# A change to a kernel

A Trainium2 kernel in raw Bass. Each change is traced through the code before it is run; then its result is given, and at the end why.

## The inputs

From the reference program:

~~~python
D_MODEL = 1024
BATCH = 1
SEQ = 256
DEPTH = 2
CHUNK = 64
N_META = 16
N_MIXERS = 2
EPS = 1e-6
GLA_HEADS = 4
GLA_KEY = D_MODEL // 2
GLA_DK = GLA_KEY // GLA_HEADS
GLA_DV = D_MODEL // GLA_HEADS
GLA_GATE_RANK = 16
GLA_TAU = 16.0
GLA_IN = 2 * GLA_KEY + 2 * D_MODEL
ATT_HEADS = 8
ATT_HEAD_DIM = D_MODEL // ATT_HEADS
KV_LATENT = 256
IDX_HEADS = 8
IDX_DIM = 64
TOPK_MAX = 256
Q_BLOCK = 128
DSA_IN = ATT_HEADS * ATT_HEAD_DIM + KV_LATENT + IDX_HEADS * IDX_DIM + IDX_DIM + IDX_HEADS
REL_BUCKETS = 32
REL_MAX_DIST = 128
D_FF = -(-(8 * D_MODEL) // (3 * 256)) * 256
N_GLA = (DEPTH + 1) // 2
N_DSA = DEPTH // 2
PAD = Q_BLOCK - N_META
N_A_LAYERS = DEPTH // 2
N_B_LAYERS = DEPTH - N_A_LAYERS
RMS_EPS = 1e-6
GN_EPS = 1e-5
ROPE_THETA = 10000.0
MASK_VALUE = -1e30
RET_HEADS = 4
RET_QK_DIM = D_MODEL // RET_HEADS
RET_V_DIM = 2 * D_MODEL // RET_HEADS
RET_IN = 2 * RET_HEADS * RET_QK_DIM + 2 * RET_HEADS * RET_V_DIM
MLA_HEADS = 8
MLA_NOPE = 128
MLA_ROPE = 64
def setup_inputs(seed=0):
    out = dict(first_inputs(seed))
    for name, value in second_inputs(seed + 1).items():
        if name != "x":
            out[name + "_2"] = value
    return out
def setup_inputs(seed=0):
    import zlib
    import numpy as np
    out = dict(_drawn_inputs(seed))
    spreads = {}
    factors = {'dsa_g_kv': 3.716,
     'norm_mix_g_2': 4.569,
     'norm_ffn_g_2': 4.986,
     'ret_gn_g_2': 8.0,
     'mla_norm_kv_g_2': 8.0,
     'mla_kv_a_norm_g_2': 8.0,
     'mla_q_a_norm_g_2': 8.0,
     'final_g_2': 2.783}
    for name, (base, spread) in spreads.items():
        noise = np.random.default_rng([zlib.crc32(name.encode()), seed]).standard_normal(out[name].shape)
        drawn = base * np.exp(spread * noise) if base else spread * noise
        out[name] = __import__('jax').numpy.asarray(drawn.astype(out[name].dtype))
    for name, factor in factors.items():
        out[name] = (out[name] * factor).astype(out[name].dtype)
    return out
~~~

## The kernel

This version passes the check below. Parts that the changes do not touch are left out, as marked.

~~~python
from contextlib import ExitStack
import numpy as np
import concourse.bass as bass
from concourse import mybir
F32 = mybir.dt.float32
F32R = mybir.dt.float32r
ALU = mybir.AluOpType
ACT = mybir.ActivationFunctionType
AX = mybir.AxisListType.X
P = 128
T = 272
NM = 16
# ... lines 13 to 20 left out
NRAW = 3
# ... lines 22 to 35 left out
C_ID, C_COSR, C_SINR, C_COSM, C_SINM, C_SCAN, C_END = 0, 128, 400, 672, 944, 1216, 1488
# ... lines 37 to 42 left out
    def wait_ge(self, sem, v):
        if v > self.top.get(sem.name, 0):
            self.top[sem.name] = v
            self.e.wait_ge(sem, v)
# ... lines 47 to 49 left out
        self.at, self.by, self.value, self.filled = {}, [], [], {}
        self.count, self.next = dict.fromkeys(sems, 0), dict.fromkeys(sems, 0)
    def take(self, w, key, by, steps=1):
# ... lines 53 to 56 left out
        self.at[key] = n
# ... lines 58 to 60 left out
    def bank(self, key):
        return self.banks[self.at[key] % 4]
    def full(self, key):
        return self.s_full, self.filled[key]
# ... lines 65 to 67 left out
    def empties(self, key, by):
        n = self.at[key]
        self.next[by] += 1
        assert self.by[n] == by and self.value[n] == self.next[by], key
        return self.sems[by]
# ... lines 73 to 76 left out
def build(nc, A, out):
    ctx = ExitStack()
    with ctx:
# ... lines 80 to 94 left out
        eps6, eps5, one, spare = (small[:, i:i + 1] for i in range(4))
# ... lines 96 to 106 left out
        ident = cst[:, C_ID:C_ID + P]
# ... lines 108 to 156 left out
        d_pt = [ar(5, P) for _ in range(2)]
        d_q = [ar(TQ) for _ in range(3)]
        d_stat = ar(4, 16)
        d_wT = d_pt[0].rearrange("p a b -> p (a b)")[:, 0:TQ]
# ... lines 161 to 183 left out
        pt = ar(10, P)
        m_pt = [pt[:, 5 * j:5 * j + 5, :] for j in range(2)]
        m_cq = ar(6, TQ)
        m_stat = ar(4, 16)
        KEYS = (slice(0, NKEY[0]), slice(NKEY[0], NE))
# ... lines 189 to 194 left out
        for name, n in ROWS:
            src = A[name]
            src = src.rearrange("a (k n) -> (a k) n" if len(src.shape) == 2 else "(k n) -> k n", n=P)
            rows.append((gcol[name], n, src))
        slabs = []
        def wslab(W, r0, kc, c0, cols=256):
            src = W[r0 * P:(r0 + kc) * P, c0:c0 + cols].rearrange("(k p) n -> p k n", p=P)
# ... lines 202 to 205 left out
            slabs.append(([(view, src)], units))
# ... lines 207 to 211 left out
        def head_slab(W):
            def view(r):
                return r[:, 0:2048].rearrange("p (a d) -> p a d", a=16)
            src = W.rearrange("h (c p) d -> p (h c) d", p=P)
            slabs.append(([(view, src)],
                          [(lambda r, j=j: view(r)[:, 8 * j:8 * j + 8, :], 8) for j in range(2)]))
        def kvb_slab(W, c0):
            def view(r):
                return r[:, 0:2048].rearrange("p (k n) -> p k n", k=4)
            src = W[:, c0:c0 + 512].rearrange("(k p) n -> p k n", p=P)
            slabs.append(([(view, src)],
# ... lines 223 to 323 left out
        def pieces(u):
            s, view, kc = units[u]
            src = view(raw[s % NRAW])
            if kc == "pad":
                return [(src, slice(0, src.shape[2]))]
            if kc == "heads":
                return [(src[:, g], slice(32 * g, 32 * g + 32)) for g in range(4)]
            return [(src, slice(0, P))]
# ... lines 332 to 335 left out
        aux = Banks(psum[4:8], s_ax, {"D": sem("s_aux_dve"), "A": sem("s_aux_act"), "d": s_dyl, "m": s_myl})
# ... lines 337 to 350 left out
        (s_dhot, s_dzero, s_bd, s_bias, s_dki, s_dcs, s_dinv, s_dc, s_dch, s_dcl, s_acc, s_best, s_mask,
         s_bm, s_dmax, s_dexp, s_drc, s_dp, s_dyh) = (
            sem(n) for n in ("s_dhot", "s_dzero", "s_bd", "s_bias", "s_dki", "s_dcs", "s_dinv", "s_dc", "s_dch", "s_dcl",
# ... lines 354 to 360 left out
        (s_mzero, s_xkh, s_xkl, s_mcs, s_kr, s_km, s_ckss, s_ckinv, s_ckn, s_xch, s_xcl, s_cqss, s_cqinv, s_cqn, s_xqh,
         s_xql, s_qr, s_mmax, s_mrc, s_mp, s_myh) = (
            sem(n) for n in ("s_mzero", "s_xkh", "s_xkl", "s_mcs", "s_kr", "s_km", "s_ckss", "s_ckinv", "s_ckn", "s_xch",
                             "s_xcl", "s_cqss", "s_cqinv", "s_cqn", "s_xqh", "s_xql", "s_qr", "s_mmax", "s_mrc", "s_mp", "s_myh"))
        s_hg, s_fac, s_out, s_qs = (sem(n) for n in ("s_hg", "s_fac", "s_out", "s_qs"))
# ... lines 366 to 380 left out
        def _(e):
# ... lines 382 to 440 left out
                    for q, k in enumerate(ks):
                        hi, lo = unit_hi(u + q), unit_lo(u + q)
                        w.wait_ge(s_hi, u + q + 1)
                        w.wait_ge(s_lo, u + q + 1)
                        w.wait_ge(x.s_hi, k + 1)
                        w.wait_ge(x.s_lo, k + 1)
                        e.matmul(ps, hi[:, j, :], x.hi[:, k, NM:T], start=(k == 0 and j % 2 == 0), stop=False)
                        e.matmul(ps, hi[:, j, :], x.lo[:, k, NM:T], start=False, stop=False)
                        i = e.matmul(ps, lo[:, j, :], x.hi[:, k, NM:T], start=False,
                                     stop=(k == KC - 1 and j % 2 == 1))
                    if j == KC - 1 or (ks[-1] == KC - 1 and j % 2 == 1):
                        i.then_inc(s_mm, 1)
                        n_mm += 1
                        lin.filled[(stage, "sum", j // 2)] = n_mm
                unit_end.extend([n_mm] * len(ks))
            def small(key, by):
                return aux.take(w, key, by)
            def done(i, key):
                nonlocal n_ax
                i.then_inc(s_ax, 1)
                n_ax += 1
                aux.filled[key] = n_ax
            def total(key, by, s_sum, v, buf, n):
                ps = small(key, by)
                w.wait_ge(s_const, 4)
                w.wait_ge(s_sum, v)
                done(e.matmul(ps[:, 0:n], ones[:, :], buf[:, 0:n], start=True, stop=True), key)
# ... lines 468 to 474 stand in the diff
                x = norm_x(2 * f + 1)
                together([(f, "g", 0), (f, "g", 1)], x, n0, T, lambda: total(
                    ("n", 2 * f + 1), "A", s_ssq[2 * f + 1], 13, ssq[0], T - n0), f in PAIRED)
                for j in range(FC // 2):
                    for c in range(4):
                        key = (f, "gu"[c // 2], 2 * j + c % 2)
                        if j or c >= 2:
                            chunk(key, "D", x, n0, T, 0, None, f in PAIRED)
                        between(4 * j + c)
                wide(f, ffn_y(f), n0, 3)
            ps = small("gain0", "D")
            w.wait_ge(s_id, 16)
            w.wait_ge(s_row0, 16)
            done(e.transpose(ps[:, 0:16], grow[0:16, :], ident[0:16, 0:16]), "gain0")
            for b, (s_in, v) in enumerate(((s_x[0], 16), (s_meta, 16), (s_x[1], 16))):
                w.wait_ge(s_in, v)
                if b == 1:
                    w.wait_ge(s_mz, 1)
                for k in range(KC):
                    ring = lin if k < 4 else aux
                    key = ("x", k)
                    ps = ring.take(w, key, "A" if k < 2 else "D") if b == 0 else ring.bank(key)
                    n = (1, 0, 2)[b]
                    i = e.transpose(ps[:, n * P:(n + 1) * P], g_stage[:, n, k * P:(k + 1) * P], ident)
                    if b == 2 and k < 4:
                        i.then_inc(s_mm, 1)
                        n_mm += 1
# ... lines 502 to 542 left out
            done(e.transpose(ps[:, 0:P], grow[:, :], ident), "gain1")
# ... lines 544 to 568 left out
                    a = t - 8
                    ps = small(("b", a), "A")
                    w.wait_ge(s_dhot, 32)
                    done(e.matmul(ps[0:8, 0:T], d_rb, d_hot[:, a, :], start=True, stop=True), ("b", a))
            ffn(0, 0, bias_rows)
            x = norm_x(2)
            def index_head(hd):
                c, m = hd // 2, hd % 2
                w.wait_ge(*lin.emptied(("di", c)))
                w.wait_ge(*lin.emptied("dki"))
                ps = small(("dI", hd), "A")
                for b in range(2):
                    i = e.matmul(ps[:, KEYS[b]], d_qi[:, c, b * P:(b + 1) * P], d_kim[:, m, 0:NKEY[b]], start=True,
                                 stop=True)
                done(i, ("dI", hd))
            def dsa_v(c):
                to_tokens(("dv", c), tmp[c % 6], *lin.emptied(("dv", c)))
            def dsa_logits(hd):
                w.wait_ge(*lin.emptied(("dq", hd)))
                ps = small(("dL", hd), "D")
                for b in range(2):
                    i = e.matmul(ps[:, KEYS[b]], d_q[hd % 3][:, b * P:(b + 1) * P], d_KT[:, hd, 0:NKEY[b]], start=True,
                                 stop=True)
                done(i, ("dL", hd))
            def weights_turned(stage, hd, E, s_p):
                Eb = [E[:, KEYS[b]] for b in range(2)]
                for b in range(2):
# ... lines 596 to 602 stand in the diff
                key = (stage + "V", hd)
                ps = small(key, stage)
                for b in range(2):
                    w.wait_ge(*aux.emptied((stage + "P", hd, b)))
                w.wait_ge(*aux.emptied((stage + "v", hd)))
                for b in range(2):
                    for g in range(b + 2):
                        i = e.matmul(ps[:, b * P:(b + 1) * P], vt[:, g, hd * P:(hd + 1) * P], pt[:, 2 * b + g, :],
                                     start=(g == 0), stop=(g == b + 1))
                done(i, key)
            together(["dki", ("dc", 0)], x, 0, T, lambda: total(("n", 2), "A", s_ssq[2], 13, ssq[0], T))
            chunk(("dc", 1), "D", x, 0, T)
            ps = small("dw8", "D")
            w.wait_ge(s_dki, 1)
            for b in range(2):
                i = e.transpose(ps[:, b * P:(b + 1) * P], d_wT[:, b * P:(b + 1) * P], ident)
            done(i, "dw8")
            for c in range(4):
                chunk(("di", c), "D", x, NM, T)
                if c >= 1:
                    index_head(2 * c - 2)
                    index_head(2 * c - 1)
                if c == 1:
                    total("dct", "A", s_dcs, 3, ssq[1], T)
            for hd in range(8):
                chunk(("dK", hd), "A", x_c, 0, T, 0, range(2 * (hd % 4), 2 * (hd % 4) + 2))
                if hd == 1:
# ... lines 630 to 636 left out
            for t in range(13):
# ... lines 638 to 643 left out
                if 0 <= t - 5 < 8:
                    attended("d", t - 5, d_vt, d_pt[(t - 5) % 2])
                if 0 <= t - 4 < 8:
                    weights_turned("d", t - 4, d_E[(t - 4) % 5], s_dp)
# ... lines 648 to 650 left out
            def new_meta(t):
                if t >= 8 and t % 2 == 0 and t < 24:
# ... lines 653 to 655 left out
                    done(e.transpose(ps[:, 0:NM], r_stage[0:NM, k * P:(k + 1) * P], ident[0:NM, 0:NM]), ("meta", k))
# ... lines 657 to 753 left out
            for t in range(13):
# ... lines 755 to 758 left out
                if 0 <= t - 4 < 8:
                    attended("m", t - 4, m_vt, m_pt[(t - 4) % 2])
                if 0 <= t - 3 < 8:
                    weights_turned("m", t - 3, m_E[(t - 3) % 4], s_mp)
# ... lines 763 to 766 left out
            def turn(k):
                for b in range(2):
# ... lines 769 to 773 left out
                    i = e.transpose(outs[n][:, (k % 4) * P:(k % 4) * P + P], e_hg[:, k, b * P:(b + 1) * P], ident)
# ... lines 775 to 802 left out
        def _(e):
            w = Seen(e)
            u = 0
            def hi():
# ... lines 807 to 815 left out
                for a, cols in pieces(u):
                    i = e.activation(unit_hi(u)[:, :, cols], a, ACT.Copy)
                i.then_inc(s_hi, 1)
                u += 1
            def x_hi(i, k, n0, g, ready):
                w.wait_ge(*ready)
                e.activation(xh[:, k, n0:T], h[:, k, n0:T], ACT.Copy, scale=g).then_inc(s_xh[i], 1)
# ... lines 823 to 846 left out
            def to_tokens(key, dst, s_zero, v):
# ... lines 848 to 850 left out
                e.activation(dst[0:NM, 0, :], ps[0:NM, 0:P], ACT.Copy)
                e.activation(dst[:, 1:3, :], ps[:, P:3 * P].rearrange("p (a b) -> p a b", a=2), ACT.Copy).then_inc(
                    aux.empties(key, "A"), 1)
            def ffn(f, n0, between):
# ... lines 855 to 863 left out
                def y_hi(c):
                    w.wait_ge(s_prod, FC * f + c + 1)
                    e.activation(ah[:, c, n0:T], tmp[2 * c % 6][:, 0:n], ACT.Copy).then_inc(s_fh, 1)
# ... lines 867 to 893 left out
            def x_first(k):
                ring = lin if k < 4 else aux
                w.wait_ge(*ring.full(("x", k)))
                e.activation(xh[:, k, :], ring.bank(("x", k))[:, P - NM:3 * P], ACT.Copy,
                             scale=G(gcol["norm_mix"] + k)).then_inc(s_xh[0], 1)
            def h_first(k):
                w.wait_ge(s_xl[0], k + 1)
                e.activation(h[:, k, :], lin.bank(("x", k))[:, P - NM:3 * P], ACT.Copy).then_inc(
# ... lines 902 to 924 left out
            def gla_read(c):
                for v in range(2):
                    key = ("gO", c, v)
                    w.wait_ge(*aux.full(key))
                    e.activation(g_O[:, 2 * c + v, :], aux.bank(key)[:, 0:T], ACT.Copy).then_inc(aux.empties(key, "A"), 1)
            def gla_y_hi(k):
                w.wait_ge(s_gmul, k + 1)
                e.activation(ah[:, k, :], g_O[:, k, :], ACT.Copy).then_inc(s_gyh, 1)
# ... lines 933 to 980 left out
                if s == 15:
                    gla_y_hi(4)
                    gla_y_hi(5)
            gla_y_hi(6)
            gla_y_hi(7)
            wide("g", 1, 1, 0, lambda k: G(gcol["norm_ffn"] + k))
            def bias_rows(t):
                if t == 5:
                    w.wait_ge(s_gyl, 8)
                    e.dma_start(d_hot, A["c_hot"].rearrange("b (a n) -> b a n", a=2)).then_inc(s_dhot, 16)
                    e.dma_start(d_rb, A["rel_bias"]).then_inc(s_dhot, 16)
                if t in (9, 10):
                    a = t - 9
                    key = ("b", a)
                    w.wait_ge(*aux.full(key))
                    e.activation(d_brow[:, a * T:a * T + T], aux.bank(key)[0:8, 0:T], ACT.Copy).then_inc(
                        aux.empties(key, "A"), 1)
                if t == 11:
                    w.wait_ge(*aux.emptied(("b", 1)))
                    e.dma_start(biasd.rearrange("h (r n) -> h r n", r=NR)[:, :, 0:LB],
                                d_brow.unsqueeze(1).broadcast_to([8, NR, LB])).then_inc(s_bd, 16)
            ffn(0, 0, bias_rows)
            wide(0, 3, 2, 0, lambda k: G(gcol["norm_mix"] + 8 + k))
            def index_head(hd):
                key = ("dI", hd)
                w.wait_ge(*aux.full(key))
                if hd >= 3:
# ... lines 1008 to 1020 stand in the diff
                e.activation(ah[:, hd, NM:T], aux.bank(key)[:, 0:TQ], ACT.Copy).then_inc(signal, 1)
            def dsa_v(c):
                to_tokens(("dv", c), d_vt[:, :, c * P:(c + 1) * P], s_dzero, 2)
            hi()
            hi()
            root(("n", 2), float(D), eps6, rbc[:, :])
            hi()
            for c in range(4):
                hi()
                if c >= 2:
                    index_head(2 * c - 4)
                    index_head(2 * c - 3)
                if c == 2:
                    root("dct", 256.0, eps6, rst[0][:, :])
                    table(ACT.Exp)
                if c == 3:
                    for k in range(2):
                        w.wait_ge(s_dc, k + 1)
                        e.activation(ah[:, 8 + k, :], d_cf[:, k, :], ACT.Copy).then_inc(s_dch, 1)
            for hd in range(8):
                if hd % 4 == 0:
                    hi()
                if hd == 0:
                    index_head(4)
                    index_head(5)
                key = ("dK", hd)
                w.wait_ge(*lin.full(key))
                w.wait_ge(s_bd, 16)
                e.activation(d_KT[:, hd, :], lin.bank(key)[:, 0:T], ACT.Copy).then_inc(lin.empties(key, "A"), 1)
                if hd == 1:
                    index_head(6)
                if hd == 3:
                    index_head(7)
            for hd in range(8):
                if hd % 4 == 0:
                    hi()
                key = ("dv", hd)
                w.wait_ge(*lin.full(key))
                if hd >= 6:
                    w.wait_ge(*aux.full(("dv", hd - 6)))
                w.wait_ge(s_acc, 16)
                e.activation(tmp[hd % 6][:, :], lin.bank(key)[:, 0:T], ACT.Copy).then_inc(lin.empties(key, "A"), 1)
                if hd >= 1:
                    dsa_v(hd - 1)
            for t in range(14):
                if t < 13:
                    hi()
# ... lines 1068 to 1074 stand in the diff
                if 0 <= hd < 8:
                    for b in range(2):
                        Eb = d_E[hd % 5][:, KEYS[b]]
                        w.wait_ge(s_dmax, 3 * hd + 3)
                        e.activation(Eb, Eb, ACT.Exp, bias=d_stat[:, 1, 2 * hd + b:2 * hd + b + 1], scale=1.0,
                                     accum_out=d_stat[:, 2, 2 * hd + b:2 * hd + b + 1]).then_inc(s_dexp, 1)
            rows_h(s_dout, 3, lambda k: G(gcol["norm_ffn"] + 8 + k))
            def new_meta(t):
                if t == 5:
                    e.dma_start(r_stage[0:NM, :], A["meta_2"]).then_inc(s_rstage, 16)
                    for hd in range(2):
                        e.dma_start(r_dk[hd], A["c_dec"][:, hd * DW:(hd + 1) * DW]).then_inc(s_dk[hd], 16)
                if t >= 9 and t % 2 == 1 and t < 25:
                    k = (t - 9) // 2
                    key = ("meta", k)
                    w.wait_ge(*aux.full(key))
                    e.activation(h[:, k, 0:NM], aux.bank(key)[:, 0:NM], ACT.Copy).then_inc(aux.empties(key, "A"), 1)
            ffn(1, NM, new_meta)
            w.wait_ge(*lin.full((1, "u", FC - 1)))
            for k in range(KC):
                w.wait_ge(*aux.emptied(("meta", k)))
                e.activation(xh[:, k, 0:NM], h[:, k, 0:NM], ACT.Copy, scale=G(gcol["norm_mix_g_2"] + k)).then_inc(s_metah, 1)
            w.wait_ge(s_gx, 2)
            wide(1, 3, 4, NM, lambda k: gx[:, k:k + 1])
            def ret_v(c):
                to_tokens(("rv", c), r_vt[:, :, c * P:(c + 1) * P], s_rzero, 1)
            def ret_out(c):
                key = ("rO", c)
                w.wait_ge(*aux.full(key))
                e.activation(r_kq[:, OC[c], :], aux.bank(key)[:, 0:T], ACT.Copy).then_inc(aux.empties(key, "A"), 1)
            def ret_after(s):
                hd, r = s // 8 - 1, s % 8
                if 0 <= hd < 4:
# ... lines 1108 to 1113 left out
                    if r == 7:
# ... lines 1115 to 1117 left out
                        e.activation(tmp[0][:, :], aux.bank(key)[:, 0:T], ACT.Copy, scale=1.0 / 512.0).then_inc(
# ... lines 1119 to 1122 left out
            def ret_y_hi(c):
                w.wait_ge(s_rmul, c + 1)
                e.activation(ah[:, c, :], r_kq[:, OC[c], :], ACT.Copy).then_inc(s_ryh, 1)
# ... lines 1126 to 1157 left out
            def mla_v(c):
                to_tokens(("mv", c), m_vt[:, :, c * P:(c + 1) * P], s_mzero, 2)
            hi()
            w.wait_ge(*lin.full((2, "o", KC - 1)))
            for k in range(KC):
                w.wait_ge(*lin.emptied((2, "o", k)))
                e.activation(ah[:, k, :], h[:, k, :], ACT.Copy, scale=G(gcol["mla_norm_kv_g_2"] + k)).then_inc(s_xkh, 1)
# ... lines 1165 to 1169 left out
            for c in range(2, 6):
# ... lines 1171 to 1173 left out
                if c == 5:
                    for k in range(4):
                        w.wait_ge(s_ckn, k + 1)
                        e.activation(ah[:, 8 + k, :], m_ck[:, k, :], ACT.Copy).then_inc(s_xch, 1)
            for hd in range(8):
                hi()
                if hd == 4:
                    root("mqt", 768.0, eps6, rst[1][:, 0:TQ])
                    table(ACT.Exp)
                if hd == 5:
                    for k in range(6):
                        w.wait_ge(s_cqn, k + 1)
                        e.activation(ah[:, 12 + k, NM:T], m_cq[:, k, :], ACT.Copy).then_inc(s_xqh, 1)
                key = ("mK", hd)
                w.wait_ge(*lin.full(key))
                e.activation(m_KT[:, hd, :], lin.bank(key)[:, 0:T], ACT.Copy).then_inc(lin.empties(key, "A"), 1)
                hi()
                if hd >= 1:
                    mla_v(hd - 1)
                key = ("mv", hd)
                w.wait_ge(*lin.full(key))
                if hd >= 2:
                    w.wait_ge(*aux.full(("mv", hd - 2)))
                e.activation(tmp[4 + hd % 2][:, :], lin.bank(key)[:, 0:T], ACT.Copy).then_inc(lin.empties(key, "A"), 1)
            for a in range(2):
                hi()
                hi()
                if a == 0:
                    mla_v(7)
# ... lines 1203 to 1209 stand in the diff
                if 0 <= hd < 8:
                    key = ("mL", hd)
                    w.wait_ge(s_mmax, 5 * hd + 5)
                    if hd >= 4:
                        w.wait_ge(*aux.full(("mP", hd - 4, 1)))
                    for b in range(2):
                        i = e.activation(m_E[hd % 4][:, KEYS[b]], aux.bank(key)[:, KEYS[b]], ACT.Exp,
                                         bias=m_stat[:, 1, 2 * hd + b:2 * hd + b + 1], scale=192.0 ** -0.5,
                                         accum_out=m_stat[:, 2, 2 * hd + b:2 * hd + b + 1])
                    i.then_inc(aux.empties(key, "A"), 1)
                if t < 8:
                    key = ("mn", t)
                    w.wait_ge(*lin.full(key))
                    if t >= 3:
                        w.wait_ge(*aux.full(("mL", t - 3)))
                    e.activation(m_q[t % 3], lin.bank(key)[:, 0:TQ], ACT.Copy).then_inc(lin.empties(key, "A"), 1)
            rows_h(s_mout, 7, lambda k: G(gcol["norm_ffn_g_2"] + 8 + k))
            ffn(3, NM, lambda t: None)
            table(ACT.Sqrt)
            for j in range(4):
                for p in range(3):
                    for c in range(2):
                        hi()
                        if p == 2:
                            k = 2 * j + c
                            w.wait_ge(*lin.emptied((3, "o", k)))
                            e.activation(e_hg[:, k, :], h[:, k, NM:T], ACT.Copy, scale=G(gcol["final_g_2"] + k)).then_inc(
# ... lines 1237 to 1240 left out
            for b in range(2):
# ... lines 1242 to 1244 left out
                e.activation(e_res[:, b, :], aux.bank(key)[:, :], ACT.Copy, scale=e_fac[:, b:b + 1]).then_inc(
                    aux.empties(key, "A"), 1)
        @block.vector
        def _(e):
# ... lines 1249 to 1397 left out
            for g in range(3):
                e.tensor_scalar(g_diag[:, g * P:(g + 1) * P], ident, token[:, g:g + 1], None, ALU.mult).then_inc(s_diag, 1)
# ... lines 1400 to 1500 left out
                    w.wait_ge(s_gsilu, s - 13)
                scaled(("gv", s) if s < 8 else ("gr", s - 8), tmp[s % 6][:, :])
            gla_merge(7)
            for k in (6, 7):
                w.wait_ge(s_gyl, k)
                w.wait_ge(s_gyh, k + 1)
                e.tensor_tensor(al[:, k, :], g_O[:, k, :], ah[:, k, :].bitcast(F32), ALU.subtract).then_inc(s_gyl, 1)
            wide("g", 1, 1, 0, 0, 0, lambda k: G(gcol["norm_ffn"] + k))
            ffn(0, 0, lambda t: None)
            wide(0, 3, 2, 0, 0, 0, lambda k: G(gcol["norm_mix"] + 8 + k))
            def index_head(hd):
                nonlocal n_acc
                w.wait_ge(*aux.emptied(("dI", hd)))
                for b in range(2):
                    t, acc = d_relu[hd % 3][:, KEYS[b]], d_acc[:, KEYS[b]]
                    if hd == 0:
                        w.wait_ge(*aux.emptied("dw8"))
                        e.tensor_scalar(acc, t, d_w8[:, b, 0:1], None, ALU.mult).then_inc(s_acc, 1)
                    else:
                        w.wait_ge(s_acc, n_acc - 1)
                        e.scalar_tensor_tensor(acc, t, d_w8[:, b, hd:hd + 1], acc, ALU.mult, ALU.add).then_inc(s_acc, 1)
                    n_acc += 1
            def best_eight(k):
                for b in range(2):
                    w.wait_ge(s_best, 4 * k + 1 + b)
                    e.max(d_best[:, b, :], d_acc[:, KEYS[b]]).then_inc(s_best, 1)
                for b in range(2):
# ... lines 1528 to 1539 stand in the diff
                w.wait_ge(*aux.full(key))
                w.wait_ge(s_y, hd + 1)
                e.tensor_tensor(al[:, hd, NM:T], aux.bank(key)[:, 0:TQ], ah[:, hd, NM:T].bitcast(F32),
                                ALU.subtract).then_inc(aux.empties(key, stage), 1)
            lo()
            lo()
            inverse(2, 0)
            w.wait_ge(*lin.full("dki"))
            ps = lin.bank("dki")
            e.scalar_tensor_tensor(d_wT, ps[:, NM:T], 8.0 ** -0.5, rbc[:, NM:T], ALU.mult, ALU.mult).then_inc(s_dki, 1)
            w.wait_ge(s_dzero, 1)
            e.tensor_tensor(d_kim[0:64, 0, :], ps[0:64, 0:T], rbc[0:64, :], ALU.mult)
            e.tensor_tensor(d_kim[64:128, 1, :], ps[0:64, 0:T], rbc[0:64, :], ALU.mult).then_inc(lin.empties("dki", "D"), 1)
            scaled(("dc", 0), d_cf[:, 0, :])
            lo()
            scaled(("dc", 1), d_cf[:, 1, :])
            for c in range(4):
                lo()
                if c == 0:
                    w.wait_ge(*aux.full("dw8"))
                    e.tensor_copy(d_w8, aux.bank("dw8")[:, 0:256].rearrange("p (b n) -> p b n", b=2)[:, :, 64:72]).then_inc(
                        aux.empties("dw8", "D"), 1)
                if c >= 2:
                    index_head(2 * c - 4)
                    index_head(2 * c - 3)
                if c == 2:
                    w.wait_ge(*aux.emptied("dct"))
                    e.reciprocal(rst[0][:, :], rst[0][:, :]).then_inc(s_dinv, 1)
# ... lines 1568 to 1576 left out
                scaled(("di", c), d_qi[:, c, :], NM)
            lo()
            index_head(4)
            index_head(5)
            lo()
            index_head(6)
            index_head(7)
            lo()
            for b in range(2):
                w.wait_ge(s_acc, 15 + b)
                e.memset(d_acc[0:64, HIDDEN[b]], OUT_OF_REACH).then_inc(s_best, 1)
            best_eight(0)
            best_eight(1)
            lo()
            best_eight(2)
            best_eight(3)
            for t in range(14):
                if t < 13:
                    lo()
                if t < 2:
                    best_eight(4 + 2 * t)
                    best_eight(5 + 2 * t)
                if t == 1:
                    w.wait_ge(s_best, 34)
                    e.tensor_scalar(d_acc, d_acc, -2.5e38, -BIG, ALU.is_ge, ALU.mult).then_inc(s_mask, 1)
                hd = t - 4
                if 0 <= hd < 8:
# ... lines 1604 to 1610 stand in the diff
                if 0 <= hd < 8:
                    E = d_E[hd % 5]
                    key = ("dL", hd)
                    w.wait_ge(*aux.full(key))
                    w.wait_ge(s_bm, hd + 1)
                    if hd >= 5:
                        w.wait_ge(*aux.full(("dP", hd - 5, 1)))
                    e.tensor_tensor(E, aux.bank(key)[:, 0:NE], d_bias[:, hd, :], ALU.add).then_inc(aux.empties(key, "D"), 1)
                    w.wait_ge(*aux.emptied(key))
                    for b in range(2):
                        e.tensor_reduce(d_stat[:, 0, 2 * hd + b:2 * hd + b + 1], E[:, KEYS[b]], AX, ALU.max).then_inc(
                            s_dmax, 1)
                    w.wait_ge(s_dmax, 3 * hd + 2)
                    e.tensor_scalar(d_stat[:, 1, 2 * hd:2 * hd + 2], d_stat[:, 0, 2 * hd:2 * hd + 2], -1.0, None,
                                    ALU.mult).then_inc(s_dmax, 1)
                if t < 8:
                    key = ("dq", t)
                    w.wait_ge(*lin.full(key))
                    if t >= 3:
                        w.wait_ge(*aux.full(("dL", t - 3)))
                    e.scalar_tensor_tensor(d_q[t % 3], lin.bank(key)[:, 0:TQ], 128.0 ** -0.5, rbc[:, NM:T], ALU.mult,
                                           ALU.mult).then_inc(lin.empties(key, "D"), 1)
            rows_h("d", s_dout, 3, lambda k: G(gcol["norm_ffn"] + 8 + k))
            def meta_square(t):
                if t >= 10 and t % 2 == 0 and t < 26:
                    k = (t - 10) // 2
                    m, total = h[:, k, 0:NM], ssq[1][:, 0:NM]
# ... lines 1638 to 1718 left out
                    e.tensor_tensor(rq, rq, ps[:, NM:T], ALU.add).then_inc(aux.empties("both", "D"), 1)
# ... lines 1720 to 1783 left out
            w.wait_ge(s_mzero, 1)
# ... lines 1785 to 1808 left out
                    w.wait_ge(s_cqinv, 1)
                    for k in range(6):
                        e.scalar_tensor_tensor(m_cq[:, k, :], m_cq[:, k, :], G(gcol["mla_q_a_norm_g_2"] + k),
                                               rst[1][:, 0:TQ], ALU.mult, ALU.mult).then_inc(s_cqn, 1)
                if hd == 5:
                    for k in range(6):
                        w.wait_ge(s_xqh, k + 1)
                        e.tensor_tensor(al[:, 12 + k, NM:T], m_cq[:, k, :], ah[:, 12 + k, NM:T].bitcast(F32),
                                        ALU.subtract).then_inc(s_xql, 1)
                lo()
            for a in range(2):
                lo()
                lo()
                if a == 1:
                    w.wait_ge(s_qr, 1)
                    w.wait_ge(*aux.full(("mv", 7)))
                rope(TQ, ("mr", a, 0), ("mr", a, 1), NM, T, cst[:, C_COSM + NM:C_COSM + T], cst[:, C_SINM + NM:C_SINM + T],
                     2 + 2 * a)
                w.wait_ge(*lin.emptied(("mr", a, 0)))
                for g in range(4):
                    rows_ = slice(32 * g, 32 * g + 32)
                    to = slice(64 * (g % 2), 64 * (g % 2) + 32)
                    i = e.tensor_tensor(m_qr[to, 2 * a + g // 2, :], tmp[0][rows_, 0:TQ], tmp[1][rows_, 0:TQ], ALU.subtract)
                i.then_inc(s_qr, 1)
            for t in range(13):
                lo()
                hd = t - 3
                if 0 <= hd < 8:
# ... lines 1837 to 1843 stand in the diff
                if 0 <= hd < 8:
                    ps = aux.bank(("mL", hd))
                    w.wait_ge(*aux.full(("mL", hd)))
                    for b in range(2):
                        e.memset(ps[0:64, HIDDEN[b]], -BIG).then_inc(s_mmax, 1)
                    for b in range(2):
                        w.wait_ge(s_mmax, 5 * hd + 1 + b)
                        e.tensor_reduce(m_stat[:, 0, 2 * hd + b:2 * hd + b + 1], ps[:, KEYS[b]], AX, ALU.max).then_inc(
                            s_mmax, 1)
                    w.wait_ge(s_mmax, 5 * hd + 4)
                    e.tensor_scalar(m_stat[:, 1, 2 * hd:2 * hd + 2], m_stat[:, 0, 2 * hd:2 * hd + 2], -(192.0 ** -0.5),
                                    None, ALU.mult).then_inc(s_mmax, 1)
            rows_h("m", s_mout, 7, lambda k: G(gcol["norm_ffn_g_2"] + 8 + k))
            ffn(3, NM, lambda t: None)
            for j in range(4):
                for p in range(3):
                    for c in range(2):
                        lo()
                        if p == 2:
                            add_h(3, 2 * j + c, NM)
                            if j == 3:
                                square(3, 2 * j + c, 8, NM)
            w.wait_ge(*lin.emptied("fac"))
            e.reciprocal(e_fac, e_fac).then_inc(s_fac, 1)
            w.wait_ge(s_fac, 1)
            for n in (2, 3):
                w.wait_ge(*aux.full(("res", n)))
                e.tensor_scalar(e_res[:, n, :], aux.bank(("res", n))[:, :], e_fac[:, n - 2:n - 1], None, ALU.mult).then_inc(
                    aux.empties(("res", n), "D"), 1)
        @block.gpsimd
        def _(e):
# ... lines 1875 to 1880 left out
            def squares(i, stage, n0, between=None):
                total = ssq[0][:, 0:T - n0]
                w.wait_ge(*aux.full(("n", i - 1)))
                for k in range(KC):
                    src, sq = h[:, k, n0:T], sqt[:, k % 2, 0:T - n0]
                    if k == 6 and between is not None:
                        pad(between)
                    if k < 6:
# ... lines 1889 to 1894 left out
                        e.tensor_tensor(sq if k else total, src, src, ALU.mult).then_inc(s_ssq[i], 1)
# ... lines 1896 to 1905 left out
            e.memset(g_a2, 0.0).then_inc(s_gz, 1)
            e.memset(g_vt[:, 0, :], 0.0).then_inc(s_gv0, 1)
            def gla_y_lo(k):
                w.wait_ge(s_gyh, k + 1)
                e.tensor_tensor(al[:, k, :], g_O[:, k, :], ah[:, k, :].bitcast(F32), ALU.subtract).then_inc(s_gyl, 1)
            for c in range(4):
                total, sq = ssq[1 + c % 2][:, :], sqt[:, c % 2, :]
                if c >= 2:
                    w.wait_ge(*aux.full(("gt", c - 2)))
                for v in range(2):
                    o = g_O[:, 2 * c + v, :]
                    w.wait_ge(*aux.emptied(("gO", c, v)))
                    e.tensor_tensor(sq if v else total, o, o, ALU.mult).then_inc(s_gsq, 1)
                w.wait_ge(s_gsq, 3 * c + 2)
                e.tensor_tensor(total, total, sq, ALU.add).then_inc(s_gsq, 1)
                if c == 3:
                    for k in range(KC - 2):
                        gla_y_lo(k)
            squares(1, "g", 0)
            e.memset(d_kim, 0.0).then_inc(s_dzero, 1)
            e.memset(d_vt[:, 0, :], 0.0).then_inc(s_dzero, 1)
            squares(2, 0, 0, PADS[1])
            total = ssq[1][:, :]
            w.wait_ge(*lin.emptied(("dc", 0)))
            e.tensor_tensor(total, d_cf[:, 0, :], d_cf[:, 0, :], ALU.mult).then_inc(s_dcs, 1)
            w.wait_ge(*lin.emptied(("dc", 1)))
            e.tensor_tensor(sqt[:, 0, :], d_cf[:, 1, :], d_cf[:, 1, :], ALU.mult).then_inc(s_dcs, 1)
# ... lines 1933 to 1938 stand in the diff
            for hd in range(3):
                hide(hd)
            for hd in range(8):
                E = d_E[hd % 5]
                w.wait_ge(s_drc, hd + 1)
                for b in range(2):
                    Eb = E[:, KEYS[b]]
                    e.tensor_scalar(Eb, Eb, d_stat[:, 3, 2 * hd + b:2 * hd + b + 1], None, ALU.mult).then_inc(s_dp, 1)
                if hd < 5:
                    hide(hd + 3)
            squares(3, "d", NM)
            e.memset(r_vt[:, 0, :], 0.0).then_inc(s_rzero, 1)
            squares(4, 1, NM)
            def ret_rope(hd, a):
                c = 4 * a + hd
                w.wait_ge(*lin.emptied(("rkq", hd, 2 * a)))
                e.tensor_tensor(r_kq[:, 2 * c, :], tmp[0][:, :], tmp[1][:, :], ALU.subtract).then_inc(s_rrope, 1)
                w.wait_ge(*lin.emptied(("rkq", hd, 2 * a + 1)))
                e.tensor_tensor(r_kq[:, 2 * c + 1, :], tmp[2][:, :], tmp[3][:, :], ALU.add).then_inc(s_rrope, 1)
            def ret_sum(hd):
                o = [r_kq[:, OC[4 * hd + v], :] for v in range(4)]
                total = ssq[1][:, :]
                w.wait_ge(*aux.full(("rm", hd - 1) if hd else "both"))
                w.wait_ge(*aux.emptied(("rO", 4 * hd + 1)))
                e.tensor_tensor(total, o[0], o[1], ALU.add).then_inc(s_rsum, 1)
                for v in (2, 3):
                    w.wait_ge(*aux.emptied(("rO", 4 * hd + v)))
# ... lines 1966 to 1981 left out
            for hd in range(4):
                if hd >= 2:
                    ret_squares(hd - 2)
                ret_rope(hd, 0)
                ret_rope(hd, 1)
                if hd >= 1:
                    ret_sum(hd - 1)
            ret_squares(2)
            for c in range(16):
                if c == 4:
                    ret_sum(3)
                if c == 7:
                    ret_squares(3)
                ret_y_lo(c)
            squares(5, "r", 0)
            e.memset(m_km, 0.0).then_inc(s_mzero, 1)
            e.memset(m_vt[:, 0, :], 0.0).then_inc(s_mzero, 1)
            squares(6, 2, 0)
            pad(PADS[2])
            def low_rank_squares(total, src, key, first, s_sum, n):
                for k, c in enumerate(first):
                    sq = sqt[:, k % 2, 0:n]
                    w.wait_ge(*lin.emptied((key, c)))
                    e.tensor_tensor(sq if k else total, src[:, c, :], src[:, c, :], ALU.mult).then_inc(s_sum, 1)
                    if k:
                        w.wait_ge(s_sum, 2 * k)
                        e.tensor_tensor(total, total, sq, ALU.add).then_inc(s_sum, 1)
# ... lines 2009 to 2014 stand in the diff
                    rows_ = slice(32 * g, 32 * g + 32)
                    to = slice(64 * (g % 2) + 32, 64 * (g % 2) + 64)
                    w.wait_ge(s_qs, 4 * a + g)
                    e.tensor_tensor(m_qr[to, 2 * a + g // 2, :], tmp[2 + 2 * a][rows_, 0:TQ], tmp[3 + 2 * a][rows_, 0:TQ],
                                    ALU.add).then_inc(s_qs, 1)
            w.wait_ge(s_qs, 8)
            for hd in range(8):
                E = m_E[hd % 4]
                w.wait_ge(s_mrc, hd + 1)
                for b in range(2):
                    Eb = E[:, KEYS[b]]
                    e.tensor_scalar(Eb, Eb, m_stat[:, 3, 2 * hd + b:2 * hd + b + 1], None, ALU.mult).then_inc(s_mp, 1)
            squares(7, "m", NM)
            squares(8, 3, NM)
        @block.sync
        def _(e):
            w = Seen(e)
            def bias_part(i):
                b, q = i % 2, i // 2 * NR
                w.wait_ge(s_bd, 16)
                e.dma_start(d_bias[q:q + NR, :, KEYS[b]], bass.AP(biasd.tensor, 255 - P * b - q, [
                    [LB, NR], [NR * (LB + 1), 8], [1, NKEY[b]]])).then_inc(s_bias, 16)
            e.dma_start(cst[:, 0:P], A["c_tab"][:, 0:P]).then_inc(s_id, 16)
            for b in range(2):
                e.dma_start(g_stage[:, 1 + b, :], A["x"][0, b * P:(b + 1) * P, :]).then_inc(s_x[b], 16)
            for s, (loads, made) in enumerate(slabs):
                if s == NRAW:
                    for r0, n, src in rows[1:]:
                        e.dma_start(grow[r0:r0 + n, :], src).then_inc(s_row, 16)
# ... lines 2044 to 2047 left out
                for view, src in loads:
                    e.dma_start(view(raw[s % NRAW]), src).then_inc(s_raw[s % NRAW], 16)
# ... lines 2050 to 2084 left out
    for hd in range(4):
# ... lines 2086 to 2102 left out
    arrays, A = {}, {}
# ... lines 2104 to 2107 left out
        A[name] = nc.dram_tensor("in_" + name, a.shape, F32, kind="ExternalInput").ap()
# ... lines 2109 to 2112 left out
~~~

## The check

Each version is built for the chip and then run in the instruction-level simulator with its race detector on. The run must end, and the outputs must be finite and agree with the reference within bounds. A version can fail by a data race, a semaphore race, a deadlock, NaN or inf, wrong values, a read of memory that it has not written, or a refusal by the build. The simulator fills memory that was never written with NaN and refuses most reads of bytes that still belong to an earlier tile.

## Change 1, to the kernel above

~~~diff
--- before.py
+++ after.py
@@ -468,7 +468,8 @@
             def to_tokens(key, src, s_src, v):
                 ps = small(key, "A")
                 w.wait_ge(s_src, v)
-                for g in range(3):
+                e.transpose(ps[0:NM, 0:P], src[:, 0:NM], ident)
+                for g in (1, 2):
                     i = e.transpose(ps[:, g * P:(g + 1) * P], src[:, WIN[g]:WIN[g] + P], ident)
                 done(i, key)
             def ffn(f, n0, between):
@@ -596,7 +597,8 @@
                     key = (stage + "P", hd, b)
                     ps = small(key, "AD"[b])
                     w.wait_ge(s_p, 2 * hd + b + 1)
-                    for g in range(b + 2):
+                    e.transpose(ps[0:NM, 0:P], Eb[b][:, 0:NM], ident)
+                    for g in range(1, b + 2):
                         i = e.transpose(ps[:, g * P:(g + 1) * P], Eb[b][:, WIN[g]:WIN[g] + P], ident)
                     done(i, key)
             def attended(stage, hd, vt, pt):
@@ -1008,13 +1010,15 @@
                     w.wait_ge(s_acc, 2 * hd - 4)
                 e.activation(d_relu[hd % 3], aux.bank(key)[:, 0:NE], ACT.Relu, scale=0.125).then_inc(
                     aux.empties(key, "A"), 1)
-            def weights_turned(stage, hd, pt):
+            def weights_turned(stage, hd, pt, s_zeros):
                 key = (stage + "P", hd, 0)
                 w.wait_ge(*aux.full(key))
                 if hd >= 2:
                     w.wait_ge(*aux.full((stage + "V", hd - 2)))
-                e.activation(pt[:, 0:2, :], aux.bank(key)[:, 0:2 * P].rearrange("p (a n) -> p a n", n=P), ACT.Copy).then_inc(
-                    aux.empties(key, "A"), 1)
+                if hd < 2:
+                    w.wait_ge(*s_zeros)
+                e.activation(pt[0:NM, 0, :], aux.bank(key)[0:NM, 0:P], ACT.Copy)
+                e.activation(pt[:, 1, :], aux.bank(key)[:, P:2 * P], ACT.Copy).then_inc(aux.empties(key, "A"), 1)
             def y_hi(stage, hd, signal):
                 key = (stage + "V", hd)
                 w.wait_ge(*aux.full(key))
@@ -1068,7 +1072,7 @@
                 if t == 1:
                     dsa_v(7)
                 if 0 <= t - 5 < 8:
-                    weights_turned("d", t - 5, d_pt[(t - 5) % 2])
+                    weights_turned("d", t - 5, d_pt[(t - 5) % 2], (s_dzero, 4))
                 if 0 <= t - 6 < 8:
                     y_hi("d", t - 6, s_dyh)
                 hd = t - 3
@@ -1203,7 +1207,7 @@
             for t in range(13):
                 hi()
                 if 0 <= t - 4 < 8:
-                    weights_turned("m", t - 4, m_pt[(t - 4) % 2])
+                    weights_turned("m", t - 4, m_pt[(t - 4) % 2], (s_mzero, 4))
                 if 0 <= t - 5 < 8:
                     y_hi("m", t - 5, s_myh)
                 hd = t - 2
@@ -1528,12 +1532,15 @@
                     cur = d_acc[:, KEYS[b]]
                     w.wait_ge(s_best, 4 * k + 3 + b)
                     e.match_replace(cur, d_best[:, b, :], cur, TAKEN).then_inc(s_best, 1)
-            def rest_turned(stage, hd, pt):
+            def rest_turned(stage, hd, pt, s_zeros):
                 key = (stage + "P", hd, 1)
                 w.wait_ge(*aux.full(key))
                 if hd >= 2:
                     w.wait_ge(*aux.full((stage + "V", hd - 2)))
-                e.tensor_copy(pt[:, 2:5, :], aux.bank(key)[:, 0:3 * P].rearrange("p (a n) -> p a n", n=P)).then_inc(
+                if hd < 2:
+                    w.wait_ge(*s_zeros)
+                e.tensor_copy(pt[0:NM, 2, :], aux.bank(key)[0:NM, 0:P])
+                e.tensor_copy(pt[:, 3:5, :], aux.bank(key)[:, P:3 * P].rearrange("p (a n) -> p a n", n=P)).then_inc(
                     aux.empties(key, "D"), 1)
             def y_lo(stage, hd, s_y):
                 key = (stage + "V", hd)
@@ -1604,7 +1611,7 @@
                     w.wait_ge(s_dexp, 2 * hd + 2)
                     e.reciprocal(d_stat[:, 3, 2 * hd:2 * hd + 2], d_stat[:, 2, 2 * hd:2 * hd + 2]).then_inc(s_drc, 1)
                 if 0 <= t - 5 < 8:
-                    rest_turned("d", t - 5, d_pt[(t - 5) % 2])
+                    rest_turned("d", t - 5, d_pt[(t - 5) % 2], (s_dzero, 4))
                 if 0 <= t - 6 < 8:
                     y_lo("d", t - 6, s_dyh)
                 hd = t - 3
@@ -1837,7 +1844,7 @@
                     w.wait_ge(*aux.emptied(("mL", hd)))
                     e.reciprocal(m_stat[:, 3, 2 * hd:2 * hd + 2], m_stat[:, 2, 2 * hd:2 * hd + 2]).then_inc(s_mrc, 1)
                 if 0 <= t - 4 < 8:
-                    rest_turned("m", t - 4, m_pt[(t - 4) % 2])
+                    rest_turned("m", t - 4, m_pt[(t - 4) % 2], (s_mzero, 4))
                 if 0 <= t - 5 < 8:
                     y_lo("m", t - 5, s_myh)
                 hd = t - 2
@@ -1933,6 +1940,9 @@
             w.wait_ge(s_dcs, 2)
             e.tensor_tensor(total, total, sqt[:, 0, :], ALU.add).then_inc(s_dcs, 1)
             w.wait_ge(s_bias, 16 * 2 * (P // NR))
+            w.wait_ge(*aux.full("dw8"))
+            for pt in d_pt:
+                e.memset(pt[:, 0:3:2, :], 0.0).then_inc(s_dzero, 1)
             w.wait_ge(s_mask, 1)
             def hide(hd):
                 e.tensor_tensor(d_bias[:, hd, :], d_bias[:, hd, :], d_acc, ALU.add).then_inc(s_bm, 1)
@@ -2009,6 +2019,9 @@
             low_rank_squares(ssq[1][:, :], m_ck, "mc", range(4), s_ckss, T)
             w.wait_ge(s_ckss, 7)
             low_rank_squares(ssq[2][:, 0:TQ], m_cq, "ma", range(6), s_cqss, TQ)
+            for pt in m_pt:
+                e.memset(pt[:, 0:3:2, :], 0.0).then_inc(s_mzero, 1)
+            w.wait_ge(s_mzero, 4)
             for a in range(2):
                 w.wait_ge(*lin.emptied(("mr", a, 1)))
                 for g in range(4):
~~~

### Trace

1. Hunks in order.
 - PE `to_tokens`: group 0 now transposes `src[:, 0:NM]` into `ps[0:NM, 0:P]`; groups 1 and 2 are unchanged.
 - PE `weights_turned`: the same for `Eb[b][:, 0:NM]`; the loop becomes `range(1, b + 2)`.
 - ACT `weights_turned`: one copy of slots 0:2 becomes `pt[0:NM, 0, :]` plus `pt[:, 1, :]`, with a new wait for `hd < 2`.
 - ACT calls pass `(s_dzero, 4)` and `(s_mzero, 4)`.
 - DVE `rest_turned`: slots 2:5 become `pt[0:NM, 2, :]` plus `pt[:, 3:5, :]`, with the same wait; its two calls pass the same pairs.
 - Pool, d stage: a wait on `aux.full("dw8")`, then two memsets of `pt[:, 0:3:2, :]`, each adding 1 to `s_dzero`.
 - Pool, m stage: two memsets of `m_pt`, each adding 1 to `s_mzero`, then a wait for 4.

2. Shapes of the new transposes. `src[:, 0:NM]` is 128 partitions by 16 columns, so `in.T @ identity` has K = 128, M = 16 and N = 128, giving a [16, 128] output. `ident` is [128, 128], matching K and N. The output starts at partition 0 and stays in one bank (columns 0:128). The kernel already turns rectangular inputs, as in `ident[0:16, 0:16]` for a 16-row input. The operands are legal.

3. Is group 0 really columns 0:16? `KEYS` splits NE at `NKEY[0]`, and `WIN` is left out. ACT `to_tokens` puts `ps[0:NM, 0:P]` in group 0 and the next two blocks in groups 1 and 2, and T = 272 = 16 + 128 + 128. The first 16 rows of the old group 0 are therefore meant to be the meta tokens at columns 0:16, which fits the layout `h[:, k, 0:NM]` written from `("meta", k)`. The old rows 16 to 127 met zero rows of V, since `d_vt[:, 0, :]` and `m_vt[:, 0, :]` are memset to 0 and only rows 0:NM are written. Dropping them changes no sum, provided the new rows of `pt` are finite.

4. `to_tokens` on the reading side. ACT reads `ps[0:NM, 0:P]` and `ps[:, P:3 * P]`. The PE writes exactly those: rows 0:16 of columns 0:128 and all rows of columns 128:384. No printed read touches rows 16 and up of the first block. `done(i, key)` hangs on the g = 2 transpose; the Trainium skill's TensorE page says matmuls complete in program order, so the un-incremented first transpose is covered.

5. PE `weights_turned`, by trips. For b = 0, g takes 1 only, and the writes are rows 0:16 of columns 0:128 and all rows of 128:256. For b = 1, g takes 1 and 2, reaching column 384. `i` is always bound. ACT reads `aux.bank(key)[0:NM, 0:P]` and `[:, P:2 * P]`; DVE reads `[0:NM, 0:P]` and `[:, P:3 * P]`. Every read word was written. The `"AD"[b]` keys have their own ring positions, and a single `empties` per key still follows the last read.

6. Is the first of each copy pair covered, having no increment? In ACT, `pt[0:NM, 0, :]` precedes the copy that carries `aux.empties(key, "A")`; in DVE, `pt[0:NM, 2, :]` precedes `pt[:, 3:5, :]`. The Trainium skill calls these two queues strict FIFO, and the later instruction's completion stands for both. The two copies of a pair touch disjoint slots and neither reads the other's result. All outputs are in SBUF, so the PSUM write rules do not apply.

7. Who writes rows 16:128 of slots 0 and 2 before `attended` reads `pt[:, 2 * b + g, :]`? Slots used are 0, 1 (b = 0) and 2, 3, 4 (b = 1). `0:3:2` names slots 0 and 2, on all 128 partitions, in both buffers. Slots 1, 3 and 4 are fully copied each head. Nothing printed rewrites rows 16 and up afterwards, so heads 2 to 7 find zeros still there.

8. The order memset, copy, matmul. hd = 0 uses buffer 0 and hd = 1 buffer 1. At hd = 0 both ACT and DVE wait for `s_dzero` 4: `d_kim` gives 1, `d_vt` 2, the two `pt` memsets 3 and 4. Four means both buffers are zeroed. The PE waits on `emptied` of `(stage + "P", hd, b)` for both b, increments which come after those waits. For hd = 2 the queue has already passed the wait, and `full((stage + "V", 0))` keeps the reader clear.

9. Does the d memset strike `d_wT`? `d_wT` is `d_pt[0]` flattened at 0:TQ, 256 columns, so slots 0 and 1. DVE writes it with `s_dki`, the PE waits for `s_dki` 1 and turns it twice, then `done(i, "dw8")`. Pool now waits for `aux.full("dw8")` before the memset, which orders it after both the write and the reads. `d_pt[0]` slot 2 and `d_pt[1]` are outside `d_wT`.

10. Do other live buffers lie under `d_pt` at that earlier moment? `d_relu` is still in use, by `index_head`. The wait `s_acc, 16` before ACT writes `tmp[hd % 6]` points at `d_relu` sharing `tmp`, not `d_pt`. `d_pt`, `d_q` and `d_stat` come from separate `ar` calls. The bias sources are past: Pool has waited for all of `s_bias`, and those DMAs follow `s_bd`. Earlier-stage tenants are finished by `squares(1, "g", 0)` and `squares(2, 0, 0, ...)`. The remaining arena declarations are left out; no printed line shows an alias.

11. The m stage. `pt = ar(10, P)` is cut into slots 0:5 and 5:10, so the memsets zero slots 0, 2, 5 and 7. Previous tenants: `squares(5, "r", 0)` and `squares(6, 2, 0)` precede on Pool, and `m_km` and `m_vt` are cleared between them. `m_cq` and `m_stat` are allocated after `pt`. Is `m_ck` inside `pt`? Its declaration is left out, and no printed view of `pt` but `m_pt` exists. The count is `m_km` 1, `m_vt` 2, memsets 3 and 4; ACT and DVE wait for 4 at hd < 2.

12. Could the new waits lock up? In d, Pool waits for `dw8`, which needs only `s_dki`, ahead of `index_head`; the memsets then run before `s_mask`, raised by DVE at t = 1. ACT and DVE first ask for 4 at t = 5, and head 0 there already needs Pool's `s_dp`, issued after the memsets. In m, `w.wait_ge(s_mzero, 4)` on Pool follows its own four memsets, so it is met. Then `m_qr` work proceeds as before.

13. Do the enlarged counts disturb older waits? DVE waits for `s_dzero` 1 and ACT for 2; for m, 1 and 2. Only Pool increments either semaphore, and the added increments come last, so a threshold of 2 still needs the first two. Pool's memsets are on SBUF fp32 with a legal outer step of two slots, as `d_vt` memsets are already legal there.

14. Weighing. No certain fault was found. The riskiest new access is Pool's memset of `d_pt[0]` over `d_wT`, closed by `w.wait_ge(*aux.full("dw8"))`; the next is the read of rows 16:128 of slots 0 and 2, closed by the `s_zeros` waits. A residual risk is an arena alias in lines left out. The forecast is that the version passes.

Verdict before the run: it passes the check (chance of passing: 86 in 100).

### Result

The version passed the check. It also gave the right result on a Trainium2 chip.

## Why change 1 passed

A near version failed with a data race:

~~~text
RaceCondition: Serialization hazard (Pool instruction with Q7 core 2 writing SBUF partitions 32-47 then Pool instruction with Q7 core 0 writing SBUF partitions 32-47): the earlier instruction is Pool instruction #236 and engine Pool is only synchronized with Pool instructions through #234 when the current instruction issues; two Q7 cores both reading, or both writing, the same 16 SBUF partitions at the same time can corrupt data and hang the Pool engine (seen on trn2 hardware). Make the Pool engine wait for the earlier instruction's completion before it issues the current one.
Earlier instruction:
[cut]
~~~

From that version to this one:

~~~diff
--- before.py
+++ after.py
@@ -2022,4 +2022,5 @@
             for pt in m_pt:
                 e.memset(pt[:, 0:3:2, :], 0.0).then_inc(s_mzero, 1)
+            w.wait_ge(s_mzero, 4)
             for a in range(2):
                 w.wait_ge(*lin.emptied(("mr", a, 1)))
~~~

The easiest place to break is Pool's step from the `m_pt` memsets to the first `m_qr` add. `e.memset(pt[:, 0:3:2, :], 0.0)` starts at partition 0, so core 2 writes partitions 32-47. The add at g = 0 writes `m_qr[to, ...]` with `to` = 32 to 64. Cores are counted from the operand's start partition, so core 0 writes 32-47.

Neither older wait covers this: `lin.emptied(("mr", a, 1))` follows DVE's work, and `w.wait_ge(s_qs, 4 * a + g)` asks for 0 on the first trip. `w.wait_ge(s_mzero, 4)` makes Pool wait for its own memsets (`m_km` 1, `m_vt` 2, `m_pt` 3 and 4).

The near version lacks only that line. Its message names core 2 then core 0 on 32-47, with Pool synchronized through #234 and the earlier instruction #236: likely the second `m_pt` memset, then the g = 0 add. The rule comes from the message; the GPSIMD page supports it by saying consecutive Pool instructions are no barrier between cores.

Before the change, the preceding Pool work was likely ordered through `s_cqss`, the `mqt` chain and the `mr` chunks, partly left out. The d memsets precede `hide`, whose operands also start at partition 0, so each core keeps its partitions.

The trace in hindsight. The forecast was right. Steps 8 and 9 closed the zeros and `d_wT` from printed waits. The deciding wait was read only for deadlock: step 12 says it "is met", and step 14 ranks `dw8` and the `s_zeros` waits as the main protections, so the cross-core write from start 0 to start 32 was never tested. Steps 10 and 11 rested on left-out arena lines, and step 3 on the left-out `WIN`. The simulator pass settles those doubts for the check, and the chip's right result adds that no harm showed in that run.

To carry over. When a Pool instruction is added, compare its operands' start partitions with those of the next Pool instruction; if different cores then meet the same 16 partitions, look for a wait on the first one's completion.
